# A change to a kernel

A Trainium2 kernel in raw Bass. Each change is traced through the code before it is run; then its result is given, and at the end why.

## The inputs

From the reference program:

~~~python
D_MODEL = 1024
BATCH = 1
SEQ = 1024
DEPTH = 1
CTX_LEN = 256
GRID_W = 64
D_MIX = D_MODEL
D_CONV = D_MIX // 2
D_RWKV = D_MIX - D_CONV
RWKV_HEAD = 64
RWKV_HEADS = D_RWKV // RWKV_HEAD
W_LORA = 64
A_LORA = 64
G_LORA = 128
N_DIR = 2
D_FF = ((8 * D_MODEL // 3 + 127) // 128) * 128
PROJ = 3 * D_CONV + 3 * D_RWKV + W_LORA + A_LORA + G_LORA
RMS_EPS = 1e-6
GN_EPS = 64e-5
DECAY_SCALE = math.exp(-0.5)
HEAD_DIM = 64
FOX_HEADS = 8
SB_HEADS = 4
POOL_GROUPS = 4
POOL_WINDOWS = (2, 4, 8, 16)
POOL_GROUP_DIM = 64
FOX_W = FOX_HEADS * HEAD_DIM
SB_W = SB_HEADS * HEAD_DIM
POOL_W = POOL_GROUPS * POOL_GROUP_DIM
D_MIX_2 = FOX_W + POOL_W + SB_W
Q_BLOCK = 128
EPS = 1e-6
NEG = -1e30
IN_SPLITS = (
    FOX_W, FOX_W, FOX_W, FOX_W,
    FOX_HEADS,
    POOL_W, POOL_W,
    SB_W, SB_W, SB_W, SB_W,
)
D_IN = sum(IN_SPLITS)
_drawn_inputs = setup_inputs
def setup_inputs(seed=0):
    out = dict(first_inputs(seed))
    for name, value in second_inputs(seed + 1).items():
        if name != "x":
            out[name + "_2"] = value
    return out
def setup_inputs(seed=0):
    import zlib
    import numpy as np
    out = dict(_drawn_inputs(seed))
    spreads = {}
    factors = {'ctx': 8.0,
     'c_ctx': 8.0,
     'ada_b': 3.484,
     'rw_w0': 2.736,
     'rw_w_up': 7.157,
     'rw_k_k': 8.0,
     'rw_k_a': 7.414,
     'rw_ln_g': 4.995,
     'rw_ln_b': 8.0,
     'ffn_conv_b': 8.0,
     'norm_g_2': 5.069,
     'q_norm_g_2': 8.0,
     'k_norm_g_2': 8.0,
     'pool_scale_2': 8.0}
    for name, (base, spread) in spreads.items():
        noise = np.random.default_rng([zlib.crc32(name.encode()), seed]).standard_normal(out[name].shape)
        drawn = base * np.exp(spread * noise) if base else spread * noise
        out[name] = __import__('jax').numpy.asarray(drawn.astype(out[name].dtype))
    for name, factor in factors.items():
        out[name] = (out[name] * factor).astype(out[name].dtype)
    return out
~~~

## The kernel

This version passes the check below. Parts that the changes do not touch are left out, as marked.

~~~python
import numpy as np
import concourse.bass as bass
import concourse.mybir as mybir
from contextlib import ExitStack
F32 = mybir.dt.float32
F32R = mybir.dt.float32r
BF16 = mybir.dt.bfloat16
ALU = mybir.AluOpType
ACT = mybir.ActivationFunctionType
P = 128
D = 1024
KD = D // P
SEQ, CTX = 1024, 256
TOK = CTX + SEQ
HEAD = 64
CH = 512
PAIRS = CH // P
NFF = 22
GRID_W = 64
GRID_H = SEQ // GRID_W
C = 64
# ... lines 22 to 26 left out
BANK = 512
# ... lines 28 to 36 left out
CONS = {}
# ... lines 38 to 42 left out
NCON, NKEPT = _at, CONS["tri"][0]
def bc(ap, axis, n):
    shape = list(ap.shape)
    return ap.unsqueeze(axis).broadcast_to(shape[:axis] + [n] + shape[axis:])
# ... lines 47 to 65 left out
def product(nc, out, w_hi, w_lo, x_hi, x_lo, nk, cols):
    for k in range(nk):
        for n, (w, x) in enumerate(((w_hi, x_hi), (w_hi, x_lo), (w_lo, x_hi))):
            last = nc.tensor.matmul(out, w[:, k, :], x[:, k, cols], start=(k == 0 and n == 0),
                                    stop=(k == nk - 1 and n == 2))
# ... lines 71 to 80 stand in the diff
    MODS, MODS_FIRST = 32, 14
    MOD_SLOT = [i % 6 for i in range(12)] + [i % 2 for i in range(12, MODS)]
    mod_use = lambda i: MOD_SLOT[:i + 1].count(MOD_SLOT[i])
    mod_before = lambda i: max((j for j in range(i) if MOD_SLOT[j] == MOD_SLOT[i]), default=-1)
    V0_FIRST = [("v", 0), ("v", 1), ("v", 2), ("k", 0), ("k", 1), ("k", 2), ("r", 1), ("r", 2)]
    WITH_CONV = [("cc", 1), ("v", 0), ("cx", 1), ("v", 1), ("v", 2), ("cc", 2), ("k", 0), ("cx", 2), ("k", 1), ("r", 1), ("k", 2),
                 ("cb", 1), ("r", 2), ("cb", 2)]
    MODS_BY = {("w", 1): 6, ("w", 2): 8, ("v", 0): 10, ("v", 1): 12, ("v", 2): 14, ("k", 1): 15, ("k", 2): 16}
# ... lines 89 to 95 stand in the diff
    chunk = {c: i for i, c in enumerate(CHUNKS)}
    last_chunk = {c[0:2]: i for i, c in enumerate(CHUNKS)}
    TILES = [(("w", 0), None, 0), (("g", 0), None, 1), (("v", 0), None, 2), (("k", 0), ("w", 0), 0), (("r", 0), ("g", 0), 1)]
    slot = {name: s for name, _, s in TILES}
    for _n in range(1, PAIRS + 1):
# ... lines 101 to 106 left out
        for x in ("cc", "v", "cx", "k", "r", "cb") if _n < PAIRS else ("cc", "cx", "cb"):
            name = (x, _c if x[0] == "c" else _n)
            slot[name] = slot[_old[x]]
# ... lines 110 to 116 stand in the diff
    ACT_READS += [("cc", PAIRS - 1, 1), ("cc", PAIRS - 1, 2)]
    DVE_READS = [(x, c, g) for c in range(PAIRS) for x in ("cx", "cb") for g in (1, 2)]
    act_read = {c: i + 1 for i, c in enumerate(ACT_READS)}
    dve_read = {c: i + 1 for i, c in enumerate(DVE_READS)}
    with ExitStack() as st:
# ... lines 122 to 128 stand in the diff
        xin, tmp = sb("xin", [P, KD, TOK]), sb("tmp", [P, KD, TOK])
        rstd = sb("rstd", [P, TOK])
        gain = sb("gain", [P, 2, KD])
# ... lines 132 to 137 stand in the diff
        sq = rn = rstd
        flat = xin[:].rearrange("p k c -> p (k c)")
# ... lines 140 to 144 left out
        silu_c, vec, con = t["silu_c"], t["vec"], t["con"]
        y, c_row = t["c_row"], t["c_silu"]
# ... lines 147 to 156 stand in the diff
        pre = [[t["h_spare"][:, x, :, P * i:P * (i + 1)] for i in range(2)] for x in range(2)]
        block_bank = (ps[PS_HEADS], ps[PS_NORM])
        quarter = lambda h, b: slice(HEAD * h + HEAD // 2 * b, HEAD * h + HEAD // 2 * (b + 1))
        conv_w, k_k, r_k, k_a = t["v_conv_a_w"], t["v_k_k"], t["v_r_k"], t["v_k_a"]
        cols = lambda g: slice(GROUPS[g][0], GROUPS[g][0] + GROUPS[g][1])
        seq = lambda g: slice(BANK * (g - 1), BANK * g)
        width = lambda g: GROUPS[g][1]
# ... lines 164 to 166 left out
        def _(sp):
            def load_w(name):
                i = tile_no[name]
                sp.wait_ge(sem("lo"), i)
                sp.dma_start(raw, d["w1"][i]).then_inc(sem("raw"), 16)
            def store_job(m, j):
                g, x = JOBS[j]
                at, n = GROUPS[g]
                s0 = at // C if g or x == 0 else STEPS
                sp.wait_ge(sem("made"), job(m, j))
                for to, rows in (((slice(0, P), slice(0, P)),) if x == 0 else ((slice(0, HEAD), slice(HEAD, P)), (slice(HEAD, P), slice(0, HEAD)))):
                    sp.dma_start(d["ops"][x, to, s0:s0 + n // C, m],
                                 ops[rows, j % 2, 0:n // C].rearrange("p s a c -> p s (a c)")).then_inc(sem(f"ops_stored{j % 2}"), 16)
# ... lines 180 to 182 left out
            def store_vt(m):
                sp.wait_ge(sem("vt"), m * 3 + 3)
                for c in range(2):
                    for h in range(2):
                        rows, heads = slice(C * c, C * c + C), slice(HEAD * h, HEAD * h + HEAD)
                        for s0, n in ((0, STEPS), (STEPS, NCTX)):
                            dst = d["vts"][s0:s0 + n, heads, m, :].rearrange("(j c) s v -> c s j v", c=2)[c]
                            sp.dma_start(dst, vt[rows, 0:n // 2, heads]).then_inc(sem("vt_stored"), 16)
# ... lines 191 to 193 left out
            def load_lora(m):
                if m:
# ... lines 196 to 220 stand in the diff
            load_w(("r", 0))
            load_w(("cc", 0))
            store_vt(0)
            load_w(("v", 1))
# ... lines 225 to 246 left out
            sp.wait_ge(sem("chunk"), chunk[("k", m, 0)] + 1)
            for j in range(2):
                sp.wait_ge(sem(f"ops_stored{j}"), 16 * (1 + j) * (NJ // 2 * m + 1))
            for i in range(2):
                for x in range(2):
                    slot = 2 * i if x == 0 else SLOTS - 2 - 2 * i
                    sp.dma_start(pre[x][i], d["ops"][x, :, slot:slot + 2, :, C:3 * C].rearrange("p j q z -> p (j q) z")).then_inc(sem(f"pre{x}{i}"), 16)
# ... lines 254 to 265 left out
            sp.wait_ge(sem("vt_stored"), 128 * PAIRS)
            sp.wait_ge(sem("bonus_stored"), 16 * PAIRS)
# ... lines 268 to 311 stand in the diff
                pe.wait_ge(sem("lo"), tile_no[(x, n)] + 1)
                if i >= 4:
                    old = CHUNKS[i - 4]
                    if old in act_read:
                        pe.wait_ge(sem("read_a"), act_read[old])
                    else:
                        pe.wait_ge(sem("read_d"), dve_read[old])
                product(nc, ps[i % 4][:, 0:width(g)], *weights(s), h_hi, h_lo, KD, cols(g)).then_inc(sem("chunk"), 1)
# ... lines 320 to 335 left out
            def turn_v(n, g):
# ... lines 337 to 341 left out
                at, m = GROUPS[g]
# ... lines 343 to 356 left out
            def scan_blocks(x, i):
                pe.wait_ge(sem(f"pre{x}{i}"), 16)
# ... lines 359 to 361 left out
                src = pre[x][i].rearrange("p (j q) (a c) -> p j q a c", j=2, a=2)
                out = block_bank[x][:].rearrange("p (j q c) -> p j q c", j=2, q=PAIRS)
                for j in range(2):
                    for q in range(PAIRS):
                        for h in range(2):
# ... lines 367 to 376 stand in the diff
            dense("v", 0, 2)
            turn_v(0, 1)
            dense("k", 0, 0)
# ... lines 380 to 442 left out
        def _(act):
            A = nc.scalar.activation
            def hi(x, n):
                i = tile_no[(x, n)]
                s = slot[(x, n)]
                act.wait_ge(sem("raw"), 16 * (i + 1))
# ... lines 449 to 457 stand in the diff
                act.wait_ge(sem("chunk"), i + 1)
                return ps[i % 4][:, 0:width(g)]
            def read(x, n, g):
# ... lines 461 to 469 left out
                A({"v": v, "k": k, "r": r}[x][:, cols(g)], there(x, n, g), ACT.Copy).then_inc(sem("read_a"), 1)
            def read_cc(c, g):
# ... lines 472 to 474 left out
                A(gcc, there("cc", c, g), ACT.Copy).then_inc(sem("read_a"), 1)
            def read_vt(n, g):
                at, m = GROUPS[g]
# ... lines 478 to 480 left out
                A(vt[:, at // P:(at + m) // P].rearrange("p j c -> p (j c)"), ps[PS_HEADS][:, 0:m], ACT.Copy).then_inc(sem("vt"), 1)
            def norm(n, g):
                act.wait_ge(sem("guarded"), n * 3 + (g + 1))
                A(rn[:, cols(g)], rn[:, cols(g)], ACT.Ln, scale=4.0 ** ROOT_SHIFT).then_inc(sem("ln"), 1)
                act.wait_ge(sem("ln"), n * 3 + (g + 1))
                A(rn[:, cols(g)], rn[:, cols(g)], ACT.Exp, scale=-0.5).then_inc(sem("norm"), 1)
            def tanhs(m, j):
# ... lines 488 to 490 left out
                act.wait_ge(sem("bias"), m + 1)
# ... lines 492 to 496 left out
            def powers(m, j):
# ... lines 498 to 502 left out
                A(cum[:, s, 0:n], cum[:, s, 0:n], ACT.Exp, scale=-DECAY_SCALE)
                A(th[:, s, 0, 0:n], th[:, s, 0, 0:n], ACT.Exp, scale=-DECAY_SCALE).then_inc(sem("powers"), 1)
                if 1 < job(m, j) <= MODS - MODS_FIRST - 1:
                    load_mod(MODS_FIRST + job(m, j))
# ... lines 507 to 561 stand in the diff
                    mods = i + 1
            hi("r", 0)
            for x, g in V0_FIRST:
# ... lines 565 to 643 left out
        def _(pool):
            TT, TS = nc.gpsimd.tensor_tensor, nc.gpsimd.tensor_scalar
            def lo(x, n):
                s = slot[(x, n)]
                pool.wait_ge(sem("hi"), tile_no[(x, n)] + 1)
                TT(weights(s)[1], raw, weights(s)[0].bitcast(F32), ALU.subtract).then_inc(sem("lo"), 1)
# ... lines 650 to 694 left out
        def _(dve):
            TT, TS, STT = nc.vector.tensor_tensor, nc.vector.tensor_scalar, nc.vector.scalar_tensor_tensor
# ... lines 697 to 707 left out
                   ALU.mult).then_inc(sem("bias"), 1)
# ... lines 709 to 712 left out
            def sums(m, j):
                if 1 < job(m, j) <= MODS - MODS_FIRST + 1:
                    modulation(MODS_FIRST + job(m, j) - 2)
                g, x = JOBS[j]
                s, n = j % 2, width(g)
                dve.wait_ge(sem("sig"), job(m, j))
                flat = [cum[:, s, 0:n], t["c_reset"][:, x, 0:n], th[:, s, 0, 0:n]]
                out, reset, data = flat if x == 0 else [a[:, ::-1] for a in flat]
                nc.vector.tensor_tensor_scan(out, reset, data, 0.0, ALU.mult, ALU.add).then_inc(sem("cum"), 1)
                TS(kd[:, s, 0:n], th[:, s, 1, 0:n], k_a[:, m:m + 1], ka1[:, m:m + 1], ALU.mult, ALU.add).then_inc(sem("km"), 1)
# ... lines 723 to 749 left out
            def guard(n, g):
                dve.wait_ge(sem("p_norms"), n * 3 + (g + 1))
                TS(rn[:, cols(g)], ps[NORM_BANK[g]][:, 0:width(g)], 1e-24, None, ALU.max).then_inc(sem("guarded"), 1)
            def normed(n, g):
# ... lines 754 to 762 left out
            def conv_in(c, g):
# ... lines 764 to 767 left out
                dve.wait_ge(sem("chunk"), chunk[x] + 1)
                TT(u[:, 1 + BANK * (g - 1):1 + BANK * g], ps[chunk[x] % 4][:], gcc, ALU.mult).then_inc(sem("read_d"), 1)
                dve.wait_ge(sem("read_d"), dve_read[x])
                dve.sem_inc(sem("u"), 1)
            def conv_taps(c):
# ... lines 773 to 775 left out
                for tap in range(3):
# ... lines 777 to 781 left out
                    else:
                        a = STT(out=y, in0=u[:, tap:tap + SEQ], scalar=w, in1=y, op0=ALU.mult, op1=ALU.add)
                    a.then_inc(sem("conv"), 1)
                dve.wait_ge(sem("conv"), c * 3 + 3)
            def conv_out(c, g):
# ... lines 787 to 842 stand in the diff
                while done < i:
                    modulation(done)
# ... lines 845 to 907 left out
def scan(nc, d, t):
    DIRS, HEADS = range(2), range(2)
    ROWS = [slice(HEAD * h, HEAD * h + HEAD) for h in HEADS]
    BATCH = 4
# ... lines 912 to 916 left out
    with ExitStack() as st:
        sem = Sems(nc, st, "c_")
        sb = lambda n, s, dt=F32: st.enter_context(nc.sbuf_tensor("c_" + n, s, dt))
# ... lines 920 to 925 left out
        with ExitStack() as early:
            pre_ring = [[early.enter_context(nc.sbuf_tensor(f"c_pre{x}{i}", [P, 2, PAIRS, 2 * C], F32)) for i in range(2)] for x in DIRS]
# ... lines 928 to 938 left out
        pre = [[slot[:].rearrange("p j q (a c) -> p a j q c", a=2) for slot in pre_ring[x]] for x in DIRS]
# ... lines 940 to 945 left out
        bank = [[st.enter_context(nc.psum_tensor(f"c_ps{x}{n}", [P, BANK], F32)) for n in range(4)] for x in DIRS]
        S = lambda name, x: sem(f"{name}{x}")
        half = lambda ap, w=0: ap[:, PAIRS * C * w:PAIRS * C * (w + 1)].rearrange("p (q c) -> p q c", q=PAIRS)
# ... lines 949 to 952 left out
        place = lambda x, u: u // 2 % 2 * 2 + (u % 2, 1 - u % 2)[x]
# ... lines 954 to 979 left out
        def _(sp):
# ... lines 981 to 992 left out
                done = sem(f"w1_raw{n}") if n < 3 else t["ahead"](f"w1_{n}")
# ... lines 994 to 1076 left out
        def _(pe):
# ... lines 1078 to 1098 left out
                    mm = nc.tensor.transpose(out[:, q], op_ring[x][u % 3][:, q, PAIR_BK[x]], t["c_ident"])
# ... lines 1100 to 1412 left out
def mix_up(nc, d, t):
    G = range(2)
    CONV = KD // 2
    PLAIN = 2
    ROWS = GRID_H // 2
    cols = lambda g: slice(BANK * g, BANK * (g + 1))
    UP_FIRST = [(0, 0), (1, 0), (0, 1), (1, 1)]
    with ExitStack() as st:
        sem = Sems(nc, st, "e_")
        sb = lambda n, s, dt=F32: st.enter_context(nc.sbuf_tensor("e_" + n, s, dt))
        hc, h2, x1, y = t["hc"], t["h2"], t["x"], t["y"]
        hi, lo = t["h2_hi"], t["h2_lo"]
        w1_raw, w1_hi, w1_lo = t["w1_raw"], t["w1_hi"], t["w1_lo"]
        w2_raw, w2_hi, w2_lo = t["w2_raw"], t["w2_hi"], t["w2_lo"]
        with ExitStack() as early:
            at_first = lambda n, s: early.enter_context(nc.sbuf_tensor("e_" + n, s, F32))[:]
# ... lines 1429 to 1434 left out
        with ExitStack() as norming:
            squared, total = (norming.enter_context(nc.sbuf_tensor("e_" + n, [P, 2, BANK], F32))[:] for n in ("squared", "total"))
# ... lines 1437 to 1443 left out
        gain = sb("gain", [P, KD])
# ... lines 1445 to 1451 left out
        w_hi = {A11: main_hi[:, 0], S1: main_hi[:, 1], A12: main_hi[:, 2], A22: main_hi[:, 3], S3: late_hi[:, 0], S4: late_hi[:, 1], S2: t["s2_hi"]}
        w_lo = {A11: main_lo[:, 0], S1: main_lo[:, 1], A12: main_lo[:, 2], A22: main_lo[:, 3], S3: late_lo[:, 0], S4: late_lo[:, 1], S2: t["s2_lo"]}
# ... lines 1454 to 1457 left out
        FIRST = (A11, A12, S1, A22)
# ... lines 1459 to 1487 left out
                sp.dma_start(x1[:, n], d["xT"][:, n]).then_inc(sem(f"x{n}"), 16)
# ... lines 1489 to 1571 left out
                mm.then_inc(sem("part"), 1)
# ... lines 1573 to 1582 left out
                mm.then_inc(sem("part"), 1)
            def sums(g):
                pe.wait_ge(sem("folded"), (KD - 1) * (g + 1))
                nc.tensor.matmul(means[:, cols(g)], t["c_ones"], total[:, g], start=True, stop=True).then_inc(sem("sums"), 1)
# ... lines 1587 to 1675 left out
                act.wait_ge(t["ahead"](f"w1_{n}") if n < 5 else sem(f"w1_raw{n}"), 16)
                act.wait_ge(sem("part"), 2 * (n - 3) + 2)
# ... lines 1678 to 1681 left out
            def squares(j):
                act.wait_ge(sem("centred"), j + 1)
                if j >= 2:
                    act.wait_ge(sem("p_var"), j - 1)
                A(sq[:, j % 2], y[:, j], ACT.Square).then_inc(sem("sq"), 1)
            def root(j):
                r = rstd[:, j % 2]
                act.wait_ge(sem("p_var"), j + 1)
                if j >= 2:
                    act.wait_ge(sem("yn"), j - 1)
                A(r, vars_[:], ACT.Ln, scale=1.0 / HEAD, bias=t["c_gneps"]).then_inc(sem("ln"), 1)
                act.wait_ge(sem("ln"), j + 1)
                A(r, r, ACT.Exp, scale=-0.5).then_inc(sem("root"), 1)
# ... lines 1695 to 1703 left out
                    act.wait_ge(sem("folded"), KD - 1)
                elif k >= 3:
                    act.wait_ge(sem("folded"), (KD - 1) * g + k - 2)
                A(squared[:, k % 2] if k else total[:, g], x1[:, k, cols(g)], ACT.Square).then_inc(sem("row_sq"), 1)
            def row_root(g):
                act.wait_ge(sem("sums"), g + 1)
                A(total[:, g], means[:, cols(g)], ACT.Ln, scale=1.0 / D, bias=t["c_eps"]).then_inc(sem("row_ln"), 1)
# ... lines 1711 to 1713 left out
                act.wait_ge(sem("pre"), KD * g + k + 1)
# ... lines 1715 to 1758 left out
                    act.wait_ge(sem("pre"), 2 * KD)
# ... lines 1760 to 1901 left out
            pool.wait_ge(sem("part"), 2 * KD)
# ... lines 1903 to 1907 left out
            pool.wait_ge(sem("part"), 4 * KD)
# ... lines 1909 to 1937 left out
                dve.wait_ge(sem("root"), j + 1)
# ... lines 1939 to 1948 left out
                dve.wait_ge(sem("part"), q + 1)
# ... lines 1950 to 1963 left out
                    dve.wait_ge(sem("folded"), (KD - 1) * g + k - 1)
                TT(total[:, g], total[:, g], squared[:, k % 2], ALU.add).then_inc(sem("folded"), 1)
# ... lines 1966 to 1969 left out
                    ).then_inc(sem("pre"), 1)
# ... lines 1971 to 2078 left out
            STT(out=gain[:], in0=t["mod"][:, 0, 32:40], scalar=1.0, in1=t["v_norm2_g"], op0=ALU.add, op1=ALU.mult).then_inc(sem("gain"), 1)
# ... lines 2080 to 2084 left out
            dve.wait_ge(sem("gain"), 1)
# ... lines 2086 to 2140 left out
    h_hi, h_lo, x, gain = mem["h_hi"], mem["h_lo"], t["x"], mem["gain"]
    first_hi, first_lo = ([h[0].rearrange("p k c -> p (k c)")[:, PART * P * i:PART * P * (i + 1)].rearrange("p (k c) -> p k c", c=P)
                           for i in range(2)] for h in (h_hi, h_lo))
    w_hi = [mem["w_hi"][:, i] for i in range(2)] + first_hi
    w_lo = [mem["w_lo"][:, i] for i in range(2)] + first_lo
# ... lines 2146 to 2149 left out
    ps, sums_ps = mem["ps"], mem["sums_ps"]
    cols = lambda g: slice(BANK * g, BANK * (g + 1))
    final_g = t["v_final_g"]
    squared, total = stage[0:2], stage[2:4]
    def load_w(sp, n):
        g, j, b = UNITS[n]
        sp.wait_ge(sem("w_lo0"), (n - 2) // 2 + 1) if n % 2 == 0 else sp.wait_ge(sem("w_lo1"), (n - 2) // 2 + 1)
        sp.dma_start(raw[:, n % 2], d["w_down"][j][:, PART * b:PART * (b + 1)]).then_inc(sem(f"w_raw{n % 2}"), 16)
# ... lines 2158 to 2162 left out
    grid, acc, act_g, last = t["grid"], t["conv_sum"], mem["gated"], NFF - 1
# ... lines 2164 to 2186 left out
        rows = slice(2 * n, 2 * n + 2)
        sp.dma_start(x[:, rows, cols(g)], d["x1s"][:, rows, cols(g)]).then_inc(sem(f"x_in{g}"), 16)
    def store_x3(sp, g, n):
        rows = slice(2 * n, 2 * n + 2)
# ... lines 2191 to 2247 left out
        pe.wait_ge(sem("folded"), (KD - 1) * (g + 1))
# ... lines 2249 to 2251 left out
            mm = nc.tensor.matmul(sums_ps[a], t["c_ones"], total[a], start=True, stop=True)
        mm.then_inc(sem("sums"), 1)
# ... lines 2254 to 2287 left out
        nc.scalar.activation(w_hi[w_slot(n)], raw[:, n % 2], ACT.Copy).then_inc(sem("w_hi"), 1)
    def squares(act, g, k):
        act.wait_ge(sem("added"), g * KD + k + 1)
        if k == 0:
            act.wait_ge(sem("z_lo"), 2 * ZT)
            if g:
                act.wait_ge(sem("h_lo"), KD)
        elif k >= 2:
            act.wait_ge(sem("folded"), g * (KD - 1) + k - 1)
        for a in range(2):
            mm = nc.scalar.activation((squared if k else total)[a], x[:, k, cols(g)], ACT.Square, scale=final_g[:, k:k + 1] if a else 1.0)
        mm.then_inc(sem("squares"), 1)
    def root(act, g, a):
        r = (r1, r3)[a]
        if a == 0:
            act.wait_ge(sem("sums"), g + 1)
            if g:
                act.wait_ge(sem("x3"), KD)
            nc.scalar.activation(r, sums_ps[0], ACT.Ln, scale=1.0 / D, bias=t["c_eps"]).then_inc(sem("ln0"), 1)
        else:
            act.wait_ge(sem("m"), 2 * (g + 1))
            nc.scalar.activation(r, r, ACT.Ln, scale=1.0 / D, bias=t["c_eps"]).then_inc(sem("ln1"), 1)
        act.wait_ge(sem(f"ln{a}"), g + 1)
        nc.scalar.activation(r, r, ACT.Exp, scale=-0.5).then_inc(sem(("r1", "r3")[a]), 1)
    def high(act, g, k):
        act.wait_ge(sem("h"), g * KD + k + 1)
        nc.scalar.activation(h_hi[g][:, k], stage[k % 4], ACT.Copy).then_inc(sem("h_hi"), 1)
# ... lines 2315 to 2380 left out
                pool.wait_ge(sem("w_hi"), n + 1)
                nc.gpsimd.tensor_tensor(w_lo[w_slot(n)], raw[:, n % 2], w_hi[w_slot(n)].bitcast(F32),
                                        ALU.subtract).then_inc(sem(f"w_lo{n % 2}"), 1)
    TT, STT = nc.vector.tensor_tensor, nc.vector.scalar_tensor_tensor
# ... lines 2385 to 2393 left out
        STT(out=xs, in0=bank_of(g, j), scalar=t["mod"][:, 0, 40 + j:41 + j], in1=xs, op0=ALU.mult, op1=ALU.add).then_inc(sem("added"), 1)
    def fold(dve, g, k):
        dve.wait_ge(sem("squares"), g * KD + k + 1)
        if k > 1:
            dve.wait_ge(sem("folded"), g * (KD - 1) + k - 1)
        for a in range(2):
            mm = TT(total[a], total[a], squared[a], ALU.add)
        mm.then_inc(sem("folded"), 1)
# ... lines 2402 to 2414 left out
            eng.wait_ge(sem("h_lo"), KD + k // 2 + 1 if g else k + 1)
# ... lines 2416 to 2418 left out
        STT(out=stage[k % 4], in0=x[:, k, cols(g)], scalar=gain[:, k:k + 1], in1=r3, op0=ALU.mult, op1=ALU.mult).then_inc(sem("h"), 1)
    def low(dve, g, k):
        dve.wait_ge(sem("h_hi"), g * KD + k + 1)
        TT(h_lo[g][:, k], stage[k % 4], h_hi[g][:, k].bitcast(F32), ALU.subtract).then_inc(sem("h_lo"), 1)
    def gpsimd_tail(pool):
        for k in range(1, KD, 2):
            pool.wait_ge(sem("h_hi"), KD + k + 1)
            nc.gpsimd.tensor_tensor(h_lo[1][:, k], stage[k % 4], h_hi[1][:, k].bitcast(F32), ALU.subtract).then_inc(sem("h_lo_pool"), 1)
    def x3(dve, g, k):
        STT(out=x[:, k, cols(g)], in0=x[:, k, cols(g)], scalar=final_g[:, k:k + 1], in1=r1, op0=ALU.mult, op1=ALU.mult).then_inc(sem("x3"), 1)
# ... lines 2429 to 2443 left out
        dve.wait_ge(sem("w_hi"), 2)
# ... lines 2445 to 2460 left out
        dve.wait_ge(sem("gain"), 1)
# ... lines 2462 to 2484 left out
def attention(nc, d, t):
# ... lines 2486 to 2498 left out
    tile_no = {n: w for w, n in enumerate(TILES)}
# ... lines 2500 to 2502 left out
    CHUNKS = START + [(n, g) for n in TILES[2:5] for g in range(2)]
# ... lines 2504 to 2520 left out
    with ExitStack() as st:
# ... lines 2522 to 2659 left out
            def dense(n, g):
                w, c = tile_no[n], chunk[(n, g)]
                if g == 0:
                    pe.wait_ge(sem("lo"), w + 1)
                if c == 0:
                    down["low_there"](pe, 0, KD - 1)
                out_bank = bank_free(c)
                for k in range(KD):
                    if c == 2:
                        down["low_there"](pe, 1, k)
                    for a, (ww, xx) in enumerate(((w_hi, h_hi), (w_hi, h_lo), (w_lo, h_hi))):
                        mm = nc.tensor.matmul(out_bank, ww[w % 2][:, k], xx[g][:, k], start=(k == 0 and a == 0), stop=(k == KD - 1 and a == 2))
                mm.then_inc(sem("chunk"), 1)
# ... lines 2673 to 2869 left out
            def weights(i, h):
                n, p = i // QT, i % QT
                act.wait_ge(sem(f"maxed{h}"), i + 1)
                if i:
                    act.wait_ge(sem("turned"), turned_before(i, 0))
                A(s2[:, h, 0:keys(p)], logits[:, h, 0:keys(p)], ACT.Exp, bias=mx[:, h:h + 1],
                  accum_out=den[:, i % 2, h:h + 1]).then_inc(sem(f"weights{h}"), 1)
# ... lines 2877 to 2996 left out
        def _(dve):
            TT, TS, STT = nc.vector.tensor_tensor, nc.vector.tensor_scalar, nc.vector.scalar_tensor_tensor
# ... lines 2999 to 3008 left out
            def pooled(j):
# ... lines 3010 to 3013 left out
                for h, win in enumerate(W_POOL[j]):
                    rows = head(h)
# ... lines 3016 to 3035 left out
            def squared(m, p):
# ... lines 3037 to 3045 left out
            def normed(m, p):
# ... lines 3047 to 3174 left out
def program(nc):
# ... lines 3176 to 3178 left out
    with ExitStack() as whole:
        ahead = Sems(nc, whole, "ahead_")
# ... lines 3181 to 3195 left out
        with ExitStack() as mixer:
# ... lines 3197 to 3201 left out
            with ExitStack() as st:
                t["raw_in"] = keep(st, "raw_in", [P, KD, P])
                t["c_row"] = keep(st, "c_row", [P, D])
                with nc.sbuf_tensor("h_spare", [P, 2, KD, TOK], F32) as spare:
# ... lines 3206 to 3209 left out
        with ExitStack() as rest:
            keep(rest, "line_rest", [P, 24], side="right")
            with nc.sbuf_tensor("x", [P, KD, SEQ], F32, side="right") as x:
                t["x"] = x[:]
            t["w_2"] = keep(rest, "w_2", [P, KD, SEQ], F32R, side="right")
            with ExitStack() as st:
# ... lines 3216 to 3220 left out
                with ExitStack() as up:
# ... lines 3222 to 3227 left out
                    with nc.sbuf_tensor("whole1", [P, KD, BANK], F32, side="right") as whole1:
# ... lines 3229 to 3248 left out
def kernel(**a):
# ... lines 3250 to 3272 left out
    at = 4 * CH
    ff = np.pad(w2[:, at:at + 8], ((0, 0), (0, P - 8)))
    w2 = np.concatenate([w2[:, 0:at], w2[:, at + 8:], ff], 1)
    FF = 28
# ... lines 3277 to 3283 stand in the diff
        "lora": np.concatenate([a["rw_w_up"][0], a["rw_a_up"][0]], 1).reshape(2, P, PAIRS, P).transpose(2, 1, 0, 3),
        "g_up": a["rw_g_up"][0],
        "w_out": turns(a["w_out"][0], np.arange(8).reshape(4, 2)),
# ... lines 3287 to 3298 left out
~~~

## The check

Each version is built for the chip and then run in the instruction-level simulator with its race detector on. The run must end, and the outputs must be finite and agree with the reference within bounds. A version can fail by a data race, a semaphore race, a deadlock, NaN or inf, wrong values, a read of memory that it has not written, or a refusal by the build. The simulator fills memory that was never written with NaN and refuses most reads of bytes that still belong to an earlier tile.

## Change 1, to the kernel above

~~~diff
--- before.py
+++ after.py
@@ -71,10 +71,11 @@
     return last
 def projections(nc, d, t):
     NADA = 16 * P
-    GADA = KD
     ROOT_SHIFT = 10
-    SLOTS_ADA = 3
-    K_DVE = K_ORDER = tuple(range(KD))
+    PIECES = [(1, 0), (1, 1), (2, 0)] + [(g, k - (g - 1)) for k in range(2, KD) for g in (1, 2)] + [(2, KD - 1)]
+    PIECES += [(0, k) for k in range(KD)]
+    NPIECES = len(PIECES)
+    piece = {x: i + 1 for i, x in enumerate(PIECES)}
     GROUPS = [(0, CTX), (CTX, BANK), (CTX + BANK, BANK)]
     JOBS = [(g, x) for g in range(3) for x in range(2)]
     NJ = len(JOBS)
@@ -89,7 +90,8 @@
     SUMS_AFTER = (1, 3, 5)
     VT_AFTER = [("v", 1), ("v", 2), ("k", 0)]
     LAST_CONV = [("cc", 1), ("cx", 1), ("cc", 2), ("cx", 2), ("cb", 1), ("cb", 2)]
-    CHUNKS = [("w", 0, 0), ("w", 0, 1), ("g", 0, 1), ("w", 0, 2), ("g", 0, 2)] + [(x, 0, g) for x, g in V0_FIRST]
+    FIRST = [("w", 0, 1), ("w", 0, 2), ("g", 0, 1), ("g", 0, 2), ("w", 0, 0)]
+    CHUNKS = FIRST + [(x, 0, g) for x, g in V0_FIRST]
     for _n in range(1, PAIRS):
         CHUNKS += [(x, _n - 1 if x[0] == "c" else _n, g) for x, g in WITH_CONV]
     CHUNKS += [(x, PAIRS - 1, g) for x, g in LAST_CONV]
@@ -110,7 +112,7 @@
             TILES.append((name, _old[x], slot[name]))
     tile_no = {name: i for i, (name, _, _) in enumerate(TILES)}
     before = {name: old for name, old, _ in TILES}
-    ACT_READS = [("w", 0, 0), ("w", 0, 1), ("g", 0, 1), ("w", 0, 2), ("g", 0, 2)] + [(x, 0, g) for x, g in V0_FIRST]
+    ACT_READS = FIRST + [(x, 0, g) for x, g in V0_FIRST]
     for _n in range(1, PAIRS):
         ACT_READS += [("cc", _n - 1, 1), ("v", _n, 0), ("v", _n, 1), ("v", _n, 2), ("cc", _n - 1, 2), ("k", _n, 0), ("k", _n, 1), ("r", _n, 1),
                       ("k", _n, 2), ("r", _n, 2)]
@@ -122,7 +124,7 @@
         sem = Sems(nc, st, "b_")
         sb = lambda n, s, dt=F32: st.enter_context(nc.sbuf_tensor("b_" + n, s, dt))
         raw = t["raw_in"]
-        with nc.sbuf_tensor("b_ada_in", [P, SLOTS_ADA, NADA], F32) as ada_in:
+        with nc.sbuf_tensor("b_ada_in", [P, 3, NADA], F32) as ada_in:
             pass
         wpool = sb("wpool", [P, 3, 2, KD, P], F32R)
         weights = lambda s: (wpool[:, (s + 2) % 3, 0], wpool[:, (s + 2) % 3, 1])
@@ -132,6 +134,7 @@
         acc = sb("acc", [P, 6])
         bias = sb("bias", [P, 4])
         ka1 = sb("ka1", [P, PAIRS])
+        gain_of_bias = sb("gain_of_bias", [P, KD])
         r, k, v, kk, wa = (tmp[:, i] for i in range(5))
         vt = tmp[:, 5].rearrange("p (j c) -> p j c", c=P)
         rkk, u = tmp[:, 6, 0:SEQ], tmp[:, 7, 0:SEQ + 2]
@@ -147,10 +150,17 @@
         adaw = [t["mod_stage"][:, s] for s in range(2)] + [flat[:, D * s:D * (s + 1)] for s in range(4)]
         ps = [st.enter_context(nc.psum_tensor(f"b_ps{n}", [P, BANK], F32)) for n in range(8)]
         PS_HEADS, PS_W, PS_A, PS_NORM = 4, 5, 6, 7
-        modps = ps[3][:, 0:32].rearrange("p (j b c) -> p c b j", j=4, b=4)
-        rowps = ps[4]
-        mod_rows = t["h_spare"][:, 1, KD - 1, CTX + BANK:TOK]
-        row_picks = t["c_ident"].rearrange("p (b z) -> p b z", z=32)[:, :, 0:2]
+        rowps = [ps[4 + i][:, 0:2 * P] for i in range(2)]
+        mod_rows = [t["h_spare"][:, 1, KD - 1, CTX + BANK + 2 * P * i:CTX + BANK + 2 * P * (i + 1)] for i in range(2)]
+        mod_cols = [ps[6 + i][:, 0:4].rearrange("p (s c) -> p s c", c=2) for i in range(2)]
+        sums_ps = [ps[2], ps[2], ps[3]]
+        flat_tmp = tmp[:].rearrange("p k c -> p (k c)")
+        squared = [flat_tmp[:, 8 * 2 * BANK:8 * 2 * BANK + KD * CTX].rearrange("p (k c) -> p k c", c=CTX)]
+        squared += [flat_tmp[:, KD * BANK * g:KD * BANK * (g + 1)].rearrange("p (k c) -> p k c", c=BANK) for g in range(2)]
+        staged = t["mod_stage"].rearrange("p s c -> p (s c)")
+        ada_place = [staged, ada_in[:, 1], flat_tmp[:, 0:NADA], flat_tmp[:, NADA:2 * NADA], flat_tmp[:, 2 * NADA:3 * NADA],
+                     staged, ada_in[:, 1], flat_tmp[:, 3 * NADA:4 * NADA]]
+        ada_cols = [place.rearrange("p (i z) -> p i z", z=2 * P) for place in ada_place]
         NORM_BANK = (PS_NORM, PS_NORM, PS_HEADS)
         BONUS_BANK = (PS_NORM, PS_HEADS)
         h_hi, h_lo = t["h_hi"], t["h_lo"]
@@ -196,25 +206,32 @@
                     sp.wait_ge(sem("p_lora"), m * NJ)
                 sp.dma_start(lora, d["lora"][m]).then_inc(sem("lora"), 16)
             sp.dma_start(vec, d["vecs"]).then_inc(sem("vecs"), 16)
-            def load_ada(i):
-                if i >= SLOTS_ADA:
-                    sp.wait_ge(sem(f"ada_used{i % SLOTS_ADA}"), i // SLOTS_ADA)
-                sp.dma_start(ada_in[:, i % SLOTS_ADA], d["ada"][i]).then_inc(sem(f"ada_in{i % SLOTS_ADA}"), 16)
-            load_ada(0)
+            def load_ada(k):
+                if k in (2, 3):
+                    sp.wait_ge(sem("sumsq"), 1)
+                elif k in (4, 7):
+                    sp.wait_ge(sem("sumsq"), 2)
+                elif k in (5, 6):
+                    sp.wait_ge(sem("ada_used"), k - 4)
+                sp.dma_start(ada_place[k], d["ada"][k]).then_inc(sem(f"ada_in{k}"), 16)
+            for g in (1, 2):
+                for part in range(2):
+                    rows = slice(4 * part, 4 * part + 4)
+                    sp.dma_start(xin[:, rows, cols(g)], d["xT"][:, rows, seq(g)]).then_inc(sem(f"x{g}{part}"), 16)
             sp.dma_start(xin[:, :, 0:CTX], d["ctxT"]).then_inc(sem("x0"), 16)
             sp.dma_start(con, d["consts"][:, 0:NKEPT]).then_inc(sem("consts"), 16)
-            sp.dma_start(t["con_mixer"], d["consts"][:, NKEPT:NCON]).then_inc(sem("consts"), 16)
-            for g in (1, 2):
-                load_ada(g)
-                sp.dma_start(xin[:, :, cols(g)], d["xT"][:, :, seq(g)]).then_inc(sem(f"x{g}"), 16)
-            load_ada(3)
+            load_ada(0)
             load_w(("w", 0))
-            for i in range(4, GADA):
-                load_ada(i)
+            for kt in range(1, 4):
+                load_ada(kt)
+            load_w(("g", 0))
+            for kt in range(4, KD):
+                load_ada(kt)
             sp.dma_start(c_row, d["c_in"].broadcast_to([P, D])).then_inc(sem("c_in"), 16)
-            for x in "gvk":
+            sp.dma_start(t["con_mixer"], d["consts"][:, NKEPT:NCON]).then_inc(sem("con_mixer"), 16)
+            for x in "vk":
                 load_w((x, 0))
-            sp.wait_ge(sem("h_lo"), 3 * len(K_DVE))
+            sp.wait_ge(sem("h_lo"), NPIECES)
             load_lora(0)
             sp.wait_ge(sem("read_a"), act_read[("g", 0, 2)])
             sp.dma_start(d["sgs"], sq[:, 0:SEQ]).then_inc(sem("sg_stored"), 16)
@@ -268,44 +285,50 @@
             sp.wait_ge(sem("conv_stored"), 16 * PAIRS)
         @block.tensor
         def _(pe):
-            def sums(g):
-                pe.wait_ge(sem("folded"), 2 * g + 2)
+            def sums(n, g):
+                pe.wait_ge(sem("folded"), 2 * n + 2)
+                if n == 0:
+                    pe.wait_ge(sem("consts"), 16)
+                elif g == 0:
+                    pe.wait_ge(sem("log"), 1)
                 for kt in range(2):
-                    mm = nc.tensor.matmul(ps[g][:, 0:width(g)], t["c_ones"], tmp[:, kt, cols(g)], start=kt == 0, stop=kt == 1)
+                    mm = nc.tensor.matmul(sums_ps[g][:, 0:width(g)], t["c_ones"], squared[g][:, kt], start=kt == 0, stop=kt == 1)
                 mm.then_inc(sem("sumsq"), 1)
-            def modulations():
-                pe.wait_ge(sem("silu_c"), 1)
-                pe.wait_ge(sem("rows_clear"), 1)
-                for i in range(GADA):
-                    pe.wait_ge(sem(f"ada_in{i % SLOTS_ADA}"), 16 * (i // SLOTS_ADA + 1))
+            def modulated(k):
+                if k == 0:
+                    pe.wait_ge(sem("silu_c"), 1)
+                    pe.wait_ge(sem("rows_clear"), 2)
+                elif k >= 2:
+                    pe.wait_ge(sem("mod_rows"), k - 1)
+                pe.wait_ge(sem(f"ada_in{k}"), 16)
+                for half in range(2):
                     for b in range(4):
-                        mm = nc.tensor.matmul(rowps[32 * b:32 * b + 2], silu_c[:, i, :], ada_in[:, i % SLOTS_ADA, BANK * b:BANK * (b + 1)],
-                                              start=(i == 0), stop=(i == KD - 1))
-                    mm.then_inc(sem(f"ada_used{i % SLOTS_ADA}"), 1)
-                    if i in SUMS_AFTER:
-                        if i == SUMS_AFTER[0]:
-                            pe.wait_ge(sem("consts"), 32)
-                        sums(SUMS_AFTER.index(i))
-                pe.wait_ge(sem("mod_rows"), 1)
-                for j in range(4):
-                    mm = nc.tensor.matmul(ps[3][:, 8 * j:8 * (j + 1)], mod_rows[:, P * j:P * (j + 1)], row_picks, start=True, stop=True)
+                        i = 4 * half + b
+                        mm = nc.tensor.matmul(rowps[k % 2][32 * b:32 * b + 2], silu_c[:, i, :], ada_cols[k][:, i], start=half == 0,
+                                              stop=half == 1)
+                mm.then_inc(sem("ada_used"), 1)
+            def picked(k):
+                pe.wait_ge(sem("mod_rows"), k + 1)
+                if k >= 2:
+                    pe.wait_ge(sem("gain"), k - 1)
+                for x in range(2):
+                    for b in range(4):
+                        mm = nc.tensor.matmul(mod_cols[k % 2][:, x], mod_rows[k % 2][:, P * x:P * (x + 1)], t["c_ident"][:, 32 * b:32 * b + 2],
+                                              start=b == 0, stop=b == 3)
                 mm.then_inc(sem("mod_cols"), 1)
-            def first_dense(names, g):
-                for x in names:
-                    pe.wait_ge(sem("lo"), tile_no[(x, 0)] + 1)
-                    i = chunk[(x, 0, g)]
+            def first_dense(g, k):
+                pe.wait_ge(sem("h_lo"), piece[(g, k)])
+                i = chunk[("w", 0, g)]
+                if k == 0:
+                    pe.wait_ge(sem("lo"), tile_no[("w", 0)] + 1)
                     if i >= 4:
                         pe.wait_ge(sem("read_a"), act_read[CHUNKS[i - 4]])
-                for k in K_ORDER:
-                    pe.wait_ge(sem("h_lo"), KD * g + k + 1)
-                    for x in names:
-                        w_hi, w_lo = weights(slot[(x, 0)])
-                        out = ps[chunk[(x, 0, g)] % 4][:, 0:width(g)]
-                        for n, (w, h) in enumerate(((w_hi, h_hi), (w_hi, h_lo), (w_lo, h_hi))):
-                            mm = nc.tensor.matmul(out, w[:, k, :], h[:, k, cols(g)], start=(k == K_ORDER[0] and n == 0),
-                                                  stop=(k == K_ORDER[-1] and n == 2))
-                        if k == K_ORDER[-1]:
-                            mm.then_inc(sem("chunk"), 1)
+                w_hi, w_lo = weights(slot[("w", 0)])
+                out = ps[i % 4][:, 0:width(g)]
+                for n, (w, h) in enumerate(((w_hi, h_hi), (w_hi, h_lo), (w_lo, h_hi))):
+                    mm = nc.tensor.matmul(out, w[:, k, :], h[:, k, cols(g)], start=(k == 0 and n == 0), stop=(k == KD - 1 and n == 2))
+                if k == KD - 1:
+                    mm.then_inc(sem("chunk"), 1)
             def dense(x, n, g):
                 i = chunk[(x, n, g)]
                 s = slot[(x, n)]
@@ -367,10 +390,23 @@
                             rows, of = slice(HEAD * h, HEAD * (h + 1)), slice(HEAD * (h ^ x), HEAD * ((h ^ x) + 1))
                             mm = nc.tensor.matmul(out[rows, j, q], src[of, j, q, 1], src[of, j, q, 0], start=True, stop=True)
                 mm.then_inc(sem(f"p_blocks{x}"), 1)
-            modulations()
-            first_dense("w", 0)
-            for g in (1, 2):
-                first_dense("wg", g)
+            sums(0, 1)
+            modulated(0)
+            sums(1, 2)
+            picked(0)
+            modulated(1)
+            sums(2, 0)
+            picked(1)
+            for g, kt in PIECES:
+                ahead = kt + 2 if g == 1 and kt + 2 < KD else None
+                if ahead:
+                    modulated(ahead)
+                if (g, kt) == (0, 0):
+                    for x in (1, 2):
+                        dense("g", 0, x)
+                first_dense(g, kt)
+                if ahead:
+                    picked(ahead)
             dense("v", 0, 0)
             dense("v", 0, 1)
             turn_v(0, 0)
@@ -449,9 +485,8 @@
                 old = before[(x, n)]
                 if old:
                     act.wait_ge(sem("chunk"), last_chunk[old] + 1)
-                else:
-                    at = GADA - SLOTS_ADA + s
-                    act.wait_ge(sem(f"ada_used{at % SLOTS_ADA}"), at // SLOTS_ADA + 1)
+                elif x == "v":
+                    act.wait_ge(sem("ada_used"), 7)
                 A(weights(s)[0], raw, ACT.Copy).then_inc(sem("hi"), 1)
             def there(x, n, g):
                 i = chunk[(x, n, g)]
@@ -507,55 +542,78 @@
             def load_mod(i):
                 if i >= 6:
                     act.wait_ge(sem("mod_used"), mod_before(i) + 1)
+                elif i == 0:
+                    act.wait_ge(sem("ada_used"), 6)
                 elif i == 2:
-                    act.wait_ge(sem("h_lo"), 3 * len(K_DVE))
+                    act.wait_ge(sem("h_lo"), NPIECES)
                 nc.scalar.dma_start(adaw[MOD_SLOT[i]], d["ada_rows"][i]).then_inc(sem(f"ada{MOD_SLOT[i]}"), 16)
-            def inputs_hi(g):
-                act.wait_ge(sem("gain"), 1)
-                act.wait_ge(sem("normed"), g + 1)
+            def rows_kept(k):
+                act.wait_ge(sem("ada_used"), k + 1)
+                if k >= 2:
+                    act.wait_ge(sem("mod_cols"), k - 1)
+                A(mod_rows[k % 2], rowps[k % 2], ACT.Copy).then_inc(sem("mod_rows"), 1)
+            def gains(k):
+                act.wait_ge(sem("mod_cols"), k + 1)
+                if k == 0:
+                    act.wait_ge(sem("gain_of_bias"), 1)
+                A(t["mod"][:, :, k], mod_cols[k % 2][:, 0], ACT.Identity, bias=t["v_ada_b"][:, k:k + 1])
+                A(gain[:, :, k], mod_cols[k % 2][:, 1], ACT.Identity, scale=t["v_norm1_g"][:, k:k + 1],
+                  bias=gain_of_bias[:, k:k + 1]).then_inc(sem("gain"), 1)
+            def input_high(g, k):
+                act.wait_ge(sem("pre"), piece[(g, k)])
                 c = 1 if g == 0 else 0
-                for kt in range(KD):
-                    A(h_hi[:, kt, cols(g)], tmp[:, kt, cols(g)], ACT.Identity, scale=gain[:, c, kt:kt + 1],
-                      bias=t["mod"][:, c, kt:kt + 1]).then_inc(sem("h_hi"), 1)
+                A(h_hi[:, k, cols(g)], xin[:, k, cols(g)], ACT.Identity, bias=t["mod"][:, c, k:k + 1]).then_inc(sem("h_hi"), 1)
+            def squares(g, part):
+                rows = slice(4 * part, 4 * part + 4) if g else slice(0, KD)
+                act.wait_ge(sem(f"x{g}{part}" if g else "x0"), 16)
+                A(squared[g][:, rows], xin[:, rows, cols(g)], ACT.Square).then_inc(sem("squares"), 1)
+            def root_log(n, g):
+                act.wait_ge(sem("sumsq"), n + 1)
+                A(rstd[:, cols(g)], sums_ps[g][:, 0:width(g)], ACT.Ln, scale=1.0 / D, bias=t["c_eps"]).then_inc(sem("log"), 1)
+            def root(n, g):
+                act.wait_ge(sem("log"), n + 1)
+                A(rstd[:, cols(g)], rstd[:, cols(g)], ACT.Exp, scale=-0.5).then_inc(sem("rstd"), 1)
             act.wait_ge(sem("vecs"), 16)
             A(silu_c, t["v_cc"].rearrange("p (k c) -> p k c", c=2), ACT.Silu).then_inc(sem("silu_c"), 1)
-            def squares(g):
-                act.wait_ge(sem(f"x{g}"), 16)
-                A(tmp[:, :, cols(g)], xin[:, :, cols(g)], ACT.Square).then_inc(sem("squares"), 1)
-            def roots(g):
-                act.wait_ge(sem("sumsq"), g + 1)
-                A(rstd[:, cols(g)], ps[g][:, 0:width(g)], ACT.Ln, scale=1.0 / D, bias=t["c_eps"]).then_inc(sem("log"), 1)
-                act.wait_ge(sem("log"), g + 1)
-                A(rstd[:, cols(g)], rstd[:, cols(g)], ACT.Exp, scale=-0.5).then_inc(sem("rstd"), 1)
-            squares(0)
-            squares(1)
+            for g in (1, 2):
+                for part in range(2):
+                    squares(g, part)
             act.wait_ge(sem("eps"), 2)
-            roots(0)
-            squares(2)
-            roots(1)
-            roots(2)
+            root_log(0, 1)
+            root(0, 1)
+            squares(0, 0)
+            rows_kept(0)
             hi("w", 0)
-            last = GADA - 1
-            act.wait_ge(sem(f"ada_used{last % SLOTS_ADA}"), last // SLOTS_ADA + 1)
-            A(mod_rows, rowps[:], ACT.Copy).then_inc(sem("mod_rows"), 1)
-            for i in range(2):
-                load_mod(i)
-            inputs_hi(0)
-            hi("g", 0)
-            inputs_hi(1)
-            inputs_hi(2)
+            gains(0)
+            root_log(1, 2)
+            rows_kept(1)
+            root_log(2, 0)
+            root(1, 2)
+            gains(1)
+            root(2, 0)
+            for n, (g, kt) in enumerate(PIECES):
+                input_high(g, kt)
+                if g == 1 and kt + 2 < KD:
+                    rows_kept(kt + 2)
+                if n and PIECES[n - 1][0] == 1 and PIECES[n - 1][1] + 2 < KD:
+                    gains(PIECES[n - 1][1] + 2)
+                if (g, kt) == (1, 3):
+                    hi("g", 0)
+                if (g, kt) == (2, 6):
+                    for i in range(2):
+                        load_mod(i)
             act.wait_ge(sem("c_in"), 16)
             A(c_row, c_row, ACT.Silu).then_inc(sem("c_row"), 1)
             hi("v", 0)
             mods = 2
-            for x, g in (("w", 0), ("w", 1), ("g", 1), ("w", 2), ("g", 2)):
+            for x, _, g in FIRST:
                 src = there(x, 0, g)
                 if x == "w":
                     A(wa[0:C, cols(g)], src[0:C], ACT.Tanh)
                     A(wa[C:P, cols(g)], src[C:P], ACT.Copy).then_inc(sem("read_a"), 1)
                 else:
                     A(sq[:, seq(g)], src, ACT.Sigmoid).then_inc(sem("read_a"), 1)
-                if (x, g) == ("w", 2):
+                if (x, g) == ("w", 0):
                     hi("k", 0)
                 for i in range(mods, MODS_BY.get((x, g), mods)):
                     load_mod(i)
@@ -787,56 +845,46 @@
                 x = ("cb", c, g)
                 dve.wait_ge(sem("chunk"), chunk[x] + 1)
                 TT(y[:, seq(g)], ps[chunk[x] % 4][:], y[:, seq(g)], ALU.mult).then_inc(sem("read_d"), 1)
-            def folded(g):
-                dve.wait_ge(sem("squares"), g + 1)
-                TT(tmp[:, 0:4, cols(g)], tmp[:, 0:4, cols(g)], tmp[:, 4:8, cols(g)], ALU.add).then_inc(sem("folded"), 1)
-                dve.wait_ge(sem("folded"), 2 * g + 1)
-                TT(tmp[:, 0:2, cols(g)], tmp[:, 0:2, cols(g)], tmp[:, 2:4, cols(g)], ALU.add).then_inc(sem("folded"), 1)
-            def inputs_normed(g):
-                dve.wait_ge(sem("rstd"), g + 1)
-                dve.wait_ge(sem("folded"), 2 * g + 2)
-                TT(tmp[:, :, cols(g)], xin[:, :, cols(g)], bc(rstd[:, cols(g)], 1, KD), ALU.mult).then_inc(sem("normed"), 1)
-            def gains():
-                dve.wait_ge(sem("mod_cols"), 1)
-                for c in range(2):
-                    TT(t["mod"][:, c, 0:16].rearrange("p (b j) -> p b j", b=4), modps[:, c],
-                       t["v_ada_b"][:, 0:16].rearrange("p (b j) -> p b j", b=4), ALU.add).then_inc(sem("mod"), 1)
-                dve.wait_ge(sem("mod"), 2)
-                for c in range(2):
-                    a = STT(out=gain[:, c], in0=t["mod"][:, c, 8:16], scalar=1.0, in1=t["v_norm1_g"], op0=ALU.add, op1=ALU.mult)
-                a.then_inc(sem("gain"), 1)
-                dve.wait_ge(sem("gain"), 1)
-                dve.wait_ge(sem("normed"), 3)
-            def inputs(g):
+            def folded(n, g):
+                dve.wait_ge(sem("squares"), (0, 2, 4)[g] if g else 5)
+                TT(squared[g][:, 0:4], squared[g][:, 0:4], squared[g][:, 4:8], ALU.add).then_inc(sem("folded"), 1)
+                dve.wait_ge(sem("folded"), 2 * n + 1)
+                TT(squared[g][:, 0:2], squared[g][:, 0:2], squared[g][:, 2:4], ALU.add).then_inc(sem("folded"), 1)
+            def input_pre(g, k):
                 c = 1 if g == 0 else 0
-                for kt in range(KD + 1):
-                    if kt < KD:
-                        TS(xin[:, kt, cols(g)], tmp[:, kt, cols(g)], gain[:, c, kt:kt + 1], t["mod"][:, c, kt:kt + 1], ALU.mult,
-                           ALU.add).then_inc(sem("full"), 1)
-                    if kt - 1 in K_DVE:
-                        dve.wait_ge(sem("h_hi"), KD * g + kt)
-                        dve.wait_ge(sem("full"), KD * g + kt)
-                        TT(h_lo[:, kt - 1, cols(g)], xin[:, kt - 1, cols(g)], h_hi[:, kt - 1, cols(g)].bitcast(F32),
-                           ALU.subtract).then_inc(sem("h_lo"), 1)
+                dve.wait_ge(sem("gain"), k + 1)
+                if k == 0:
+                    dve.wait_ge(sem("rstd"), (3, 1, 2)[g])
+                STT(out=xin[:, k, cols(g)], in0=xin[:, k, cols(g)], scalar=gain[:, c, k:k + 1], in1=rstd[:, cols(g)], op0=ALU.mult,
+                    op1=ALU.mult).then_inc(sem("pre"), 1)
+            def input_low(g, k):
+                c = 1 if g == 0 else 0
+                dve.wait_ge(sem("h_hi"), piece[(g, k)])
+                STT(out=h_lo[:, k, cols(g)], in0=xin[:, k, cols(g)], scalar=t["mod"][:, c, k:k + 1], in1=h_hi[:, k, cols(g)].bitcast(F32),
+                    op0=ALU.add, op1=ALU.subtract).then_inc(sem("h_lo"), 1)
             nc.vector.memset(t["c_eps"], RMS_EPS).then_inc(sem("eps"), 1)
             nc.vector.memset(t["c_gneps"], GN_EPS).then_inc(sem("eps"), 1)
-            nc.vector.memset(rowps[:], 0.0).then_inc(sem("rows_clear"), 1)
-            folded(0)
-            folded(1)
-            inputs_normed(0)
-            folded(2)
-            inputs_normed(1)
-            inputs_normed(2)
-            gains()
-            for g in range(3):
-                inputs(g)
+            for i in range(2):
+                nc.vector.memset(ps[4 + i][:], 0.0).then_inc(sem("rows_clear"), 1)
+            dve.wait_ge(sem("vecs"), 16)
+            STT(out=gain_of_bias[:], in0=t["v_ada_b"][:, KD:2 * KD], scalar=1.0, in1=t["v_norm1_g"], op0=ALU.add,
+                op1=ALU.mult).then_inc(sem("gain_of_bias"), 1)
+            folded(0, 1)
+            folded(1, 2)
+            folded(2, 0)
+            input_pre(*PIECES[0])
+            for n in range(NPIECES):
+                if n + 1 < NPIECES:
+                    input_pre(*PIECES[n + 1])
+                input_low(*PIECES[n])
             TS(ka1[:], k_a, -1.0, 1.0, ALU.mult, ALU.add).then_inc(sem("ka1"), 1)
-            dve.wait_ge(sem("h_hi"), 3 * KD)
+            dve.wait_ge(sem("h_hi"), NPIECES)
             nc.vector.memset(r[:, 0:CTX], 0.0).then_inc(sem("ka1"), 1)
             nc.vector.memset(u[:, 0:1], 0.0).then_inc(sem("ka1"), 1)
             nc.vector.memset(u[:, SEQ + 1:SEQ + 2], 0.0).then_inc(sem("ka1"), 1)
             dve.wait_ge(sem("ka1"), 4)
             dve.wait_ge(sem("c_row"), 1)
+            dve.wait_ge(sem("con_mixer"), 16)
             biases(0)
             done = 0
             for g, i in ((0, MODS_FIRST - 2), (1, MODS_FIRST - 1), (2, MODS_FIRST)):
@@ -3277,7 +3325,7 @@
     given = {
         "vecs": np.concatenate([vec[n] for n in VECS], 1), "consts": constants(),
         "xT": featmajor(a["x"][0]), "ctxT": featmajor(a["ctx"][0]),
-        "ada": a["ada_w"][0][:, 0:2 * D].reshape(KD, P, 2 * D),
+        "ada": a["ada_w"][0][:, 0:2 * D].reshape(KD, P, 2, KD, P).transpose(3, 1, 0, 2, 4).reshape(KD, P, 2 * D),
         "ada_rows": a["ada_w"][0].T[2 * D:].reshape(32, P, D), "c_in": a["c"],
         "w1": np.ascontiguousarray(tiles(w_in)[np.array([24, 25, 20, 16, 12] + [n for j in range(1, PAIRS) for n in
                                                         (3 + j, 20 + j, 7 + j, 16 + j, 12 + j, j - 1)] + [7, 11, 3])]),
~~~

### Trace

1. Hunks in order.
- Constants: `PIECES`, 24 pairs; (1,0)=1, (1,1)=2, (2,0)=3, (2,7)=16, (0,0)=17, (0,7)=24.
- `CHUNKS`, `ACT_READS` start w1, w2, g1, g2, w0: banks 0, 1, 2, 3, 0.
- `ada_in` size unchanged; `gain_of_bias` adds 32 B.
- Views: `rowps` banks 4/5, `mod_cols` 6/7, `sums_ps` 2, 2, 3; `squared` and `ada_place` in `tmp`, `mod_stage`, `ada_in[:, 1]`.
- SP: split x loads, `ada_in0..7`, `con_mixer` on its own semaphore.
- PE: `sums`, `modulated`, `picked`, `first_dense`, new order.
- ACT: `hi` wait, `load_mod(0)` wait, `rows_kept`, `gains`, `input_high`.
- DVE: `folded`, `input_pre`, `input_low`.
- Host: `ada` relaid.

2. Aliases in `tmp` (10240 floats). `squared[1]`=0:4096, `squared[2]`=4096:8192, `squared[0]`=8192:10240. Places 2, 3 are 0:2048 and 2048:4096, loaded after `sumsq` 1, given by `sums(0, 1)`, which waited `folded` 2. Places 4, 7 are 4096:6144 and 6144:8192, loaded after `sumsq` 2, given by `sums(1, 2)`. Places 5, 6 reuse 0, 1 after `ada_used` 1, 2. Is `wa` (5120:6400) written over places 4 and 7 early? ACT passed `ada_used` 8 in `rows_kept(7)` before that write. The DVE memsets of `r` and `u` follow `h_hi` 24 and `rstd` 3, downstream of `ada_used` 8 and `sumsq` 3. No overlap is left open.

3. `wpool` over `ada_in`. `weights(s)` uses `(s + 2) % 3`: w goes to 2, g to 0, v to 1. Only `ada_in[:, 1]` remains in use (k=1, 6). `hi("v", 0)` waits `ada_used` 7, the end of `modulated(6)`, and Pool's `lo` follows `hi`. `load_mod(0)` overwrites `staged` after `ada_used` 6, the end of `modulated(5)`; `load_mod(1)` is issued behind that wait. `load_mod(2)` into `xin` waits `h_lo` 24.

4. Values. `transpose(3, 1, 0, 2, 4)` gives [k, p, i, x, c], so `ada_cols[k][:, i]` is [128, 256], shift then scale. Quadrant b sums i=b (`start`) and i=4+b. The Trainium skill, PSUM — Partial Sum Buffer, states that `first_mm` clears bits, not data, per bank and written quadrant, and that groups in different quadrants are independent. In `picked`, group x=0 ends before x=1 starts, so its data survives. `c_ident[:, 32b:32b+2]` picks rows 32b and 32b+1; the other rows hold the memset's 0.0 (`rows_clear` 2 for two memsets), so no NaN times zero. `gain` = m·g + (b+1)·g, the old (m+b+1)·g. `h_hi` = x·gain·rstd + shift, `h_lo` = that sum minus `h_hi`. The arithmetic agrees with the old one up to rounding. `mod` columns 8:16 are no longer written; the printed later reads are 32:40 and 40+j.

5. Counts. `squares`: g1 gives 2, g2 gives 4, g0 gives 5, matching `(0, 2, 4)[g] if g else 5`. `rstd` order g1, g2, g0 matches `(3, 1, 2)[g]`. `chunk` increments at (1,7), (2,7), g1, g2, (0,7): indices 0 to 4. `act_read[("g", 0, 2)]`=4, after both sigmoids. Each printed semaphore has one incrementing engine or one DMA.

6. PSUM banks. Bank 2: `sums(2, 0)` waits `log` 1, the read by `root_log(0, 1)`. `dense("g", 0, 1)` and `dense("g", 0, 2)` write banks 2, 3 with i<4 and no wait of their own; PE passed `h_lo` 16, behind `h_hi`, issued after `root(1, 2)` and `root(2, 0)` waited `log` 2 and 3. The same `h_lo` 16 covers all k of groups 1 and 2. Bank 0 for w0 waits `read_a` 1. `modulated(k)` waits `mod_rows` k-1, the copy of k-2 from the same bank. `rows_kept(k)` waits `mod_cols` k-1. `picked(k)` waits `gain` k-1. Later use of banks 4 to 7: PE passed `mod_rows` 8, and `h_lo` of (1,7), which lies behind `gain` 8.

7. `mod_rows` is `h_spare[:, 1, 7, 768:1280]`, written by `rows_kept` before `picked` reads it. If it shares bytes with `h_lo[:, 7, cols(2)]`, that write is `input_low(2, 7)`, after DVE's wait on `gain` 8, which follows `mod_cols` 8. The allocation lines are left out.

8. Can the three-engine loop stall? Index n counts from 0.
- n=0: DVE pre0 needs `gain` 1, `rstd` 1; pre1 needs `gain` 2. All come from ACT's prologue, whose needs (`sumsq` 3, `mod_cols` 2, `raw` 16) PE and SP meet without `h_lo`.
- n=1: `rows_kept(3)` needs `modulated(3)`, behind `first_dense(1, 0)` (`h_lo` 1, low0 needs `h_hi` 1; `lo` 1) and `picked(2)` (`mod_rows` 3, from n=0). `gains(2)` follows.
- n=2: `gains(3)` needs `picked(3)`, behind `h_lo` 2; low1 is issued before pre3 blocks on `gain` 3.
- n=5, (1,3): `rows_kept(5)` needs `h_lo` 5; low4 sits behind pre5, needing `gain` 4 from n=4. Correction: `gain` 4 is `gains(3)`, from n=2, earlier still. `hi("g", 0)` needs `raw` 32, loaded after `lo` 1.
- Last: `gains(7)` at n=10 needs low9; pre13, (1,7), needs `gain` 8 and gets it.
- (0,0): PE waits `read_a` 1. ACT first finishes 24 `input_high`, whose `pre` no longer depend on PE, then `c_in` and `hi("v", 0)` (`raw` 48 after `lo` 2). `chunk` 1 is already given.
The chain advances on every trip.

9. Reordered reads. `load_mod(6)` now blocks ACT after w2 until `mod_used` 1. DVE reaches `modulation(0)` after `c_row`, `con_mixer` and `biases(0)`; ACT gave `c_row` earlier, and SP's `load_w(("k", 0))` needs only `lo` 3. `hi("k", 0)` waits `chunk` 5 and stands after the w0 read. The sigmoid overwrites `rstd[0:1024]` after ACT waited `pre` 24, the last reader of it.

10. `mod[:, :, k]` is written by an activation without an increment; the next activation raises `gain`. Readers are `input_high` (through `pre`) and `input_low` (through `h_hi`). The Trainium skill, PSUM — Partial Sum Buffer, gives ScalarE's queue as strict FIFO; every reader waits on an increment of a later instruction of that engine, across a DVE round trip. This is the thinnest ordering among the new ones.

11. Removed waits: PE's `consts` 32 becomes 16, and only DVE waits `con_mixer`. Which constants lie in `con_mixer`, and whether PE or Pool read them, is left out. `c_ones` and `c_ident` are read again in later phases. The body of `modulation` and any use of `sem("mod")` are left out too.

12. Legality. Matmul outputs are fp32, at most 512 columns, starting at partitions 0, 32, 64, 96. ACT reads PSUM with [P,1] SBUF pointers. Both STT inputs start at partition 0. Each DMA increments by 16.

13. Weighing. The printed lines show no unordered access, no wait cycle and no wrong index. The riskiest new access is the DMA of `ada` tiles into `tmp` over `squared`, closed by `sp.wait_ge(sem("sumsq"), 1)` and `sp.wait_ge(sem("sumsq"), 2)`. The residual risk is a race on `con_mixer` in omitted lines or on the `mod` write of step 10. The version is expected to pass.

Verdict before the run: it passes the check (chance of passing: 80 in 100).

### Result

The version passed the check. It also gave the right result on a Trainium2 chip.

## Why change 1 passed

A near version failed with a data race:

~~~text
PsumBankConflict: PSUM bank conflict (core 0): PE WRITE(b_ps5) and the earlier Activation READ(b_ps5) both use PSUM bank 5, partitions 0-31, and nothing orders them: the earlier instruction is Activation instruction #25 and engine PE is only synchronized with Activation instructions through #23.
Prior Instruction I-2395 : ACT Activation out=[dt.float32@b_gain_set+2:[[16, 128], [8, 2]]] in=[dt.float32@b_ps5_set+10:[[512, 128], [1, 2]], dt.float32@b_gain_of_bias_set+2:[[8, 128], [1, 1]], dt.float32@vec_set+2:[[369, 128], [1, 1]], 0] func=ActivationFunctionType.Identity  update:S[b_gain]++1
[cut]
~~~

From that version to this one (the hunks that bear on the fault; 2 others are left out):

~~~diff
--- before.py
+++ after.py
@@ -151,8 +151,8 @@
         ps = [st.enter_context(nc.psum_tensor(f"b_ps{n}", [P, BANK], F32)) for n in range(8)]
         PS_HEADS, PS_W, PS_A, PS_NORM = 4, 5, 6, 7
-        rowps = [ps[4][:, 2 * P * i:2 * P * (i + 1)] for i in range(2)]
+        rowps = [ps[4 + i][:, 0:2 * P] for i in range(2)]
         mod_rows = [t["h_spare"][:, 1, KD - 1, CTX + BANK + 2 * P * i:CTX + BANK + 2 * P * (i + 1)] for i in range(2)]
-        mod_cols = ps[5][:, 0:4 * KD].rearrange("p (k s c) -> p k s c", s=2, c=2)
-        sums_ps = [ps[6], ps[6], ps[7]]
+        mod_cols = [ps[6 + i][:, 0:4].rearrange("p (s c) -> p s c", c=2) for i in range(2)]
+        sums_ps = [ps[2], ps[2], ps[3]]
         flat_tmp = tmp[:].rearrange("p k c -> p (k c)")
         squared = [flat_tmp[:, 8 * 2 * BANK:8 * 2 * BANK + KD * CTX].rearrange("p (k c) -> p k c", c=CTX)]
@@ -310,7 +310,9 @@
             def picked(k):
                 pe.wait_ge(sem("mod_rows"), k + 1)
+                if k >= 2:
+                    pe.wait_ge(sem("gain"), k - 1)
                 for x in range(2):
                     for b in range(4):
-                        mm = nc.tensor.matmul(mod_cols[:, k, x], mod_rows[k % 2][:, P * x:P * (x + 1)], t["c_ident"][:, 32 * b:32 * b + 2],
+                        mm = nc.tensor.matmul(mod_cols[k % 2][:, x], mod_rows[k % 2][:, P * x:P * (x + 1)], t["c_ident"][:, 32 * b:32 * b + 2],
                                               start=b == 0, stop=b == 3)
                 mm.then_inc(sem("mod_cols"), 1)
@@ -555,6 +557,6 @@
                 if k == 0:
                     act.wait_ge(sem("gain_of_bias"), 1)
-                A(t["mod"][:, :, k], mod_cols[:, k, 0], ACT.Identity, bias=t["v_ada_b"][:, k:k + 1])
-                A(gain[:, :, k], mod_cols[:, k, 1], ACT.Identity, scale=t["v_norm1_g"][:, k:k + 1],
+                A(t["mod"][:, :, k], mod_cols[k % 2][:, 0], ACT.Identity, bias=t["v_ada_b"][:, k:k + 1])
+                A(gain[:, :, k], mod_cols[k % 2][:, 1], ACT.Identity, scale=t["v_norm1_g"][:, k:k + 1],
                   bias=gain_of_bias[:, k:k + 1]).then_inc(sem("gain"), 1)
             def input_high(g, k):
~~~

The tightest place is the hand-over of `mod_cols` from `picked` on PE to `gains` on ScalarE. The rule is in the Trainium skill, PSUM — Partial Sum Buffer: two engines may not use one bank and quadrant at once, even on disjoint columns. The message agrees.

In the near version every k lay in `ps[5][:, 0:4 * KD]`. I-2395 reads `b_ps5` at +10 and writes `b_gain` at +2: k=2, s=1 (4·2+2), the second activation of `gains(2)`. The message is cut before the writer. It is likely `picked(3)`, columns 12:16, which waited only `mod_rows` 4. `rows_kept(3)` raises that count just ahead of the two activations of `gains(2)`, which fits #23 against #25. `picked(1)` and `picked(2)` were safe, because `rows_kept(1)` follows `gains(0)` and `rows_kept(2)` follows `gains(1)`.

`picked(3)` and `gains(2)` are still unordered in the passing version. `mod_cols = [ps[6 + i][:, 0:4]...` with `mod_cols[k % 2]` keeps them apart: bank 7 against bank 6. Reuse of a bank is ordered by `pe.wait_ge(sem("gain"), k - 1)`, the end of `gains(k - 2)`. That wait alone would not have cured the near version: for k=3 it covers `gains(1)` (not run).

The trace in hindsight. Step 1 decided it: step 1's "`mod_cols` 6/7". The trace never said that `picked(3)` runs unordered beside `gains(2)`, kept apart by bank alone, and step 13 ranked the `tmp` loads as riskier.

One false statement, step 5: "one incrementing engine or one DMA". `raw` is raised by every `load_w`, and `vt_stored` by 8 DMAs per `store_vt` (8·16=128). Step 6's "no wait of their own" holds for the banks alone: `dense` waits `lo` for its weights.

Steps 7 and 11, and the later use of banks 4 to 7 in step 6, rested on left-out lines. The run settles, for the checker, the doubts on `con_mixer`, `sem("mod")` and the `mod` write of step 10.

To carry over. When a change pipelines PE writes and ScalarE reads of small PSUM results across trips, list each trip's bank, not its columns, and find which ScalarE instruction raises the count that PE waits on. A write for trip k+1 must follow the read of trip k or land in another bank or quadrant.
